# A change to a kernel

A Trainium2 kernel in raw Bass. Each change is traced through the code before it is run; then its result is given, and at the end why.

## The inputs

From the reference program:

~~~python
D_MODEL = 1024
BATCH = 1
SEQ = 512
DEPTH = 1
DEC_BATCH = 8
DEC_SEQ = 4
PAST_LEN = 4096
PAGE_SIZE = 128
RWKV_HEADS = 8
RWKV_HEAD_DIM = 64
RWKV_WIDTH = RWKV_HEADS * RWKV_HEAD_DIM
LORA_W = 64
LORA_A = 64
LORA_V = 32
LORA_G = 128
RWKV_SPLITS = (RWKV_WIDTH, 2 * RWKV_WIDTH, 3 * RWKV_WIDTH, 3 * RWKV_WIDTH + LORA_W, 3 * RWKV_WIDTH + LORA_W + LORA_A)
RWKV_COLS = 3 * RWKV_WIDTH + LORA_W + LORA_A + LORA_G
GN_EPS = RWKV_HEAD_DIM * 1e-5
CONV_WIDTH = 31
CONV_CH = 512
CONV_BUF = CONV_WIDTH - 1
N_MEM = 256
MEM_HEADS = 4
MEM_HEAD_DIM = 128
MEM_WIDTH = MEM_HEADS * MEM_HEAD_DIM
N_BRANCH = 3
OFF_GLU = RWKV_COLS
OFF_Q = OFF_GLU + 2 * CONV_CH
OFF_GATE = OFF_Q + MEM_WIDTH
IN_COLS = OFF_GATE + N_BRANCH * D_MODEL
N_EXPERTS = 128
TOP_K = 8
D_EXPERT = 256
D_SHARED = 256
ROUTED_SCALE = 2.5
MOE_BLOCK = 64
LN_EPS = 1e-5
ALPHA = (2 * DEPTH) ** 0.25
BETA = (8 * DEPTH) ** -0.25
kernel_name = 'rwkv7_conformer_memattn_moe_deepnorm_step'
~~~

The reference program's inputs, by name, type and shape:

~~~text
x_prompt: float32 [1, 512, 1024]
x_sample: float32 [8, 4, 1024]
state_wkv: float32 [1, 8, 8, 64, 64]
state_shift: float32 [1, 8, 1024]
state_conv: float32 [1, 8, 30, 512]
cache_mem_k: float32 [1, 8, 256, 4, 128]
cache_mem_v: float32 [1, 8, 256, 4, 128]
mem_prompt: float32 [1, 256, 1024]
w_in: float32 [1, 1024, 6400]
w_in_vmix: float32 [0, 1024, 32]
mu_shift: float32 [1, 1792]
mu_vmix: float32 [0, 32]
w0: float32 [1, 512]
w_up: float32 [1, 64, 512]
a0: float32 [1, 512]
a_up: float32 [1, 64, 512]
v0: float32 [0, 512]
v_up: float32 [0, 32, 512]
g_up: float32 [1, 128, 512]
k_k: float32 [1, 512]
k_a: float32 [1, 512]
r_k: float32 [1, 8, 64]
lnx_g: float32 [1, 512]
lnx_b: float32 [1, 512]
w_o_a: float32 [1, 512, 1024]
conv_w: float32 [1, 31, 512]
conv_b: float32 [1, 512]
cn_g: float32 [1, 512]
cn_b: float32 [1, 512]
w_o_b: float32 [1, 512, 1024]
w_mem_kv: float32 [1, 1024, 1024]
w_o_c: float32 [1, 512, 1024]
w_out: float32 [1, 1024, 1024]
ln1_g: float32 [1, 1024]
ln1_b: float32 [1, 1024]
ln2_g: float32 [1, 1024]
ln2_b: float32 [1, 1024]
w_router: float32 [1, 1024, 128]
b_router: float32 [1, 128]
w_e1: float32 [1, 128, 1024, 256]
w_e3: float32 [1, 128, 1024, 256]
w_e2: float32 [1, 128, 256, 1024]
w_s1: float32 [1, 1024, 256]
w_s3: float32 [1, 1024, 256]
w_s2: float32 [1, 256, 1024]
~~~

## The kernel

This version passes the check below. Parts that the changes do not touch are left out, as marked.

~~~python
from contextlib import ExitStack
import concourse.bass as bass
from concourse import mybir
F32 = mybir.dt.float32
U32 = mybir.dt.uint32
I32 = mybir.dt.int32
ALU = mybir.AluOpType
ACT = mybir.ActivationFunctionType
AX = mybir.AxisListType
ds = bass.ds
P = 128
D = 1024
KD = D // P
SEQ, BS, TS = 512, 8, 4
SB = TS + 1
NS = BS * SB
NT = SEQ + NS
# ... lines 18 to 20 left out
HD = 64
CH = 64
# ... lines 23 to 41 left out
NTT = len(TILES)
# ... lines 43 to 67 left out
class Memory:
    def __init__(self, nc, ctx):
        self.nc, self.ctx, self.sems = nc, ctx, {}
        self.arena = self.sb("arena", [P, ARENA])
# ... lines 72 to 86 left out
        self.ps = [ctx.enter_context(nc.psum_tensor(f"bank{i}", [P, 512], F32)) for i in range(8)]
# ... lines 88 to 101 left out
    def at(self, offset, *shape):
# ... lines 103 to 106 left out
        v = self.arena[:, offset:offset + n]
# ... lines 108 to 116 left out
def stage_load(nc, m, io):
# ... lines 118 to 141 left out
    with nc.Block() as block:
# ... lines 143 to 168 left out
        def _(pool):
            pool.memset(m.ident[:], 1.0)
            pool.drain()
            pool.affine_select(out=m.ident[:], in_=m.ident[:], compare_op=ALU.is_equal, fill=0.0, base=0,
# ... lines 173 to 190 left out
            pool.affine_select(out=m.fold[0:HD, :], in_=m.fold[0:HD, :], compare_op=ALU.is_equal, fill=0.0, base=0,
                               pattern=[[-1, HD]], channel_multiplier=1)
            pool.affine_select(out=m.fold[HD:P, :], in_=m.fold[HD:P, :], compare_op=ALU.is_equal, fill=0.0, base=0,
                               pattern=[[-1, HD]], channel_multiplier=1)
            pool.drain()
            pool.affine_select(out=m.upper[:, 0, :], in_=m.upper[:, 0, :], compare_op=ALU.is_gt, fill=0.0, base=0,
                               pattern=[[1, P]], channel_multiplier=-1)
            pool.affine_select(out=m.upper[:, 1, :], in_=m.upper[:, 1, :], compare_op=ALU.is_ge, fill=0.0, base=0,
                               pattern=[[1, P]], channel_multiplier=-1)
            pool.affine_select(out=m.lower[:], in_=m.lower[:], compare_op=ALU.is_gt, fill=0.0, base=0,
                               pattern=[[-1, P]], channel_multiplier=1)
            pool.iota(m.slot[:], pattern=[[0, 2], [1, SLOTS]], base=0, channel_multiplier=0, allow_small_or_imprecise_dtypes=True)
            pool.iota(m.row[:], pattern=[[P, NTT]], base=0, channel_multiplier=1, allow_small_or_imprecise_dtypes=True)
            pool.drain()
            pool.affine_select(out=m.valid[:], in_=m.valid[:], compare_op=ALU.is_gt, fill=0.0, base=NS,
                               pattern=[[0, 1]], channel_multiplier=-1)
            pool.drain()
            for j in range(KW):
                for h in range(2):
                    cols = spread[:, h * HD:(h + 1) * HD]
                    pool.affine_select(out=cols, in_=cols, compare_op=ALU.not_equal, fill=1.0, base=-32 * j - 16 * h,
                                       pattern=[[0, HD]], channel_multiplier=1)
                pool.drain()
            for b in range(BS):
                pool.affine_select(out=m.valid[:], in_=m.valid[:], compare_op=ALU.not_equal, fill=0.0, base=-SB * b,
                                   pattern=[[0, 1]], channel_multiplier=1)
                pool.drain()
            pool.sem_inc(s_const, 1)
# ... lines 219 to 302 left out
def piece(q, first, every, count):
    i, rest = divmod(q - first, every)
    return i if rest == 0 and 0 <= i < count else None
def stage_front(nc, m, io):
# ... lines 307 to 327 left out
    up, down, before = m.at(O_UP, KW, SEQ), m.at(O_DOWN, KW, SEQ), cum
# ... lines 329 to 347 left out
    with nc.Block() as block:
# ... lines 349 to 438 left out
        def _(pe):
# ... lines 440 to 578 left out
            def prepare(q):
                for g, (at, bank) in enumerate(LORA_AT):
                    if at == q:
# ... lines 582 to 585 left out
                        if bank == 2:
# ... lines 587 to 593 left out
                        for h, (a, b) in enumerate(halves):
                            mm = pe.matmul(m.ps[bank + h][:, 0:HALF], w_wa[r, j * P:(j + 1) * P], proj[r, T_WA, 1 + a:1 + b],
# ... lines 596 to 605 left out
                for j, (at, bank) in enumerate(OUTGATE_AT):
                    if at == q:
# ... lines 608 to 614 left out
                        for h, (a, b) in enumerate(halves):
                            mm = pe.matmul(m.ps[bank + h][:, 0:HALF], w_g[:, j * P:(j + 1) * P], proj[:, T_G, 1 + a:1 + b],
                                           start=True, stop=True)
                        mm.then_inc(s_g, 1)
                for j, (at, bank) in enumerate(SPREAD_AT):
                    if at == q:
# ... lines 621 to 629 left out
                        for h, (a, b) in enumerate(halves):
                            mm = pe.matmul(m.ps[bank + h][:, 0:HALF], spread[32 * j:32 * j + 32, :],
                                           norm[32 * j:32 * j + 32, a:b], start=True, stop=True)
                        mm.then_inc(s_back, 1)
                for j, (at, bank) in enumerate(BONUS_AT):
                    if at == q:
# ... lines 636 to 640 left out
                        for h, (a, b) in enumerate(halves):
                            mm = pe.matmul(m.ps[bank + h][:, 0:HALF], m.heads[:, :], terms[j % 2][:, a:b], start=True, stop=True)
# ... lines 643 to 664 left out
        def _(act):
            act.sem_inc(s_free, 2)
            def copy_tiles(first, tile, count, func):
                with act.Fori(0, count // 2) as i:
                    for u in range(2):
                        act.wait_ge(s_mm, 2 * i + first + u + 1)
                        act.activation(proj[:, ds(2 * i + tile + u, 1), 1:1 + HALF], m.ps[2 * u][:, 0:HALF], func)
                        act.activation(proj[:, ds(2 * i + tile + u, 1), 1 + HALF:PW], m.ps[2 * u + 1][:, 0:HALF], func)\
                           .then_inc(s_ev, 1)
                        act.wait_ge(s_ev, 2 * i + first + u + 1)
                        act.sem_inc(s_free, 1)
# ... lines 676 to 743 left out
            def prepare(q):
# ... lines 745 to 749 left out
                for g, (at, bank) in enumerate(LORA_AT):
                    if at == q:
                        j, out, vec = g // 2, (rate, agate)[g % 2], (V_W0, V_A0)[g % 2]
                        act.wait_ge(s_lora, g + 1)
                        for h, (a, b) in enumerate(halves):
                            last = act.activation(out[:, j, a:b], m.ps[bank + h][:, 0:HALF], ACT.Sigmoid,
                                                  bias=m.vec[:, vec + j:vec + j + 1])
                        last.then_inc(s_lc, 1)
                for j, (at, bank) in enumerate(OUTGATE_AT):
                    if at == q:
                        act.wait_ge(s_g, j + 1)
                        for h, (a, b) in enumerate(halves):
                            last = act.activation(outg[:, j, a:b], m.ps[bank + h][:, 0:HALF], ACT.Copy)
# ... lines 763 to 799 left out
        def _(dve):
# ... lines 801 to 822 left out
            for j in range(KW):
                cols = sample_cols(conv[:, j, SEQ:NT])
                dve.tensor_scalar(cols, cols, m.vec[:, V_CB + j:V_CB + j + 1], None, ALU.add)
# ... lines 826 to 876 left out
            def spread_product(j, bank):
                dve.wait_ge(s_back, j + 1)
                for h, (a, b) in enumerate(halves):
                    last = dve.tensor_tensor(kkey[:, j, a:b], m.ps[bank + h][:, 0:HALF], kkey[:, j, a:b], ALU.mult)
# ... lines 881 to 888 left out
            def prepare(q):
# ... lines 890 to 920 left out
                for j, (at, bank) in enumerate(SPREAD_AT):
                    if at == q:
                        spread_product(j, bank)
# ... lines 924 to 960 left out
def wkv_programs(m, io):
# ... lines 962 to 965 left out
    up, down, before = m.at(O_UP, KW, SEQ), m.at(O_DOWN, KW, SEQ), m.at(O_BEFORE, KW, NT)
# ... lines 967 to 981 left out
    LEVELS = 6
# ... lines 983 to 987 left out
    s_u, s_un, s_sa, s_sac = sem("rhs_done"), sem("rhs_copied"), sem("sa_done"), sem("sa_copied")
# ... lines 989 to 1016 left out
    def gpsimd(pool):
# ... lines 1018 to 1057 left out
        for t in range(TS):
            sample_step(t)
            pool.drain()
            pool.sem_inc(sem("sample_steps_done"), 1)
# ... lines 1062 to 1074 left out
    def tensor(pe):
# ... lines 1076 to 1079 left out
        def chunk(n, u):
# ... lines 1081 to 1090 left out
            for lv in range(LEVELS):
                for p in range(KW):
# ... lines 1093 to 1103 left out
                    cols = 128 if lv < LEVELS - 2 else 64
                    last = product(out[:, 0:cols], g[:, 2, :], g[:, 0:2].rearrange("p q t -> p (q t)")[:, 0:cols],
# ... lines 1106 to 1112 left out
            for p in range(KW):
                pe.wait_ge(s_r, 20 * n + KW * (LEVELS - 2) + p + 1)
                pe.wait_ge(s_un, 4 * n + p + 1)
                product(a(p)[:, 64:128], grown[LEVELS % 2][:, p, 0, :], rhs[:, p, :], start=True, stop=True).then_inc(s_sa, 1)
# ... lines 1117 to 1130 left out
    def scalar(act):
        def values(n, u):
            act.activation(vvec[u], val[:, :, ds(n * CH, CH)], ACT.Copy).then_inc(s_v, 1)
        def chunk(n, u, more):
            if more:
                values(n + 1, 1 - u)
            for lv in range(LEVELS - 1):
                for p in range(KW):
                    act.wait_ge(s_sq, 24 * n + KW * lv + p + 1)
                    first = 1 if lv < LEVELS - 2 else 2
                    act.activation(grown[(lv + 1) % 2][:, p, first:3].rearrange("p q t -> p (q t)"),
                                   level_bank(p, lv)[:, first * HD:3 * HD], ACT.Copy).then_inc(s_na, 1)
# ... lines 1143 to 1145 left out
            for p in range(KW):
                act.wait_ge(s_sa, 4 * n + p + 1)
                act.activation(sa[:, p, :], a(p)[:, 64:128], ACT.Copy).then_inc(s_sac, 1)
            for p in range(KW):
                act.wait_ge(s_y, 4 * n + p + 1)
                act.activation(yout[:, p, ds(n * CH, CH)], b(p)[:, 0:64], ACT.Copy).then_inc(s_yc, 1)
        act.sem_inc(s_yc, 4)
# ... lines 1153 to 1159 left out
    def vector(dve):
        def vectors(n, u):
            cols = ds(n * CH, CH)
            dve.tensor_tensor(qri[u][:, :, 0, :], kkey[:, :, cols], before[:, :, cols], ALU.mult)
            dve.tensor_tensor(bvec[u], bkey[:, :, cols], up[:, :, cols], ALU.mult)
            dve.tensor_tensor(qri[u][:, :, 1, :], rec[:, :, cols], down[:, :, cols], ALU.mult)
            dve.tensor_tensor(kvec[u], key[:, :, cols], up[:, :, cols], ALU.mult).then_inc(s_bd, 1)
        def chunk(n, u, more):
# ... lines 1168 to 1185 left out
            for p in range(KW):
                dve.tensor_scalar(sdec[:, p, :], state[:, p, :], down[:, p, ds(n * CH + CH - 1, 1)], None, ALU.mult)
            dve.drain()
            for p in range(KW):
                dve.wait_ge(s_st, 4 * n + p + 1)
                dve.wait_ge(s_sa, 4 * n + p + 1)
                dve.scalar_tensor_tensor(out=state[:, p, :], in0=a(p)[:, 128:192],
                                         scalar=down[:, p, ds(n * CH + CH - 1, 1)],
# ... lines 1194 to 1196 left out
        dve.sem_inc(s_sd, 4)
# ... lines 1198 to 1205 left out
O_MERGED = O_KKEY
assert O_MERGED + KD * NT <= O_EXT
def load_w13(sp, m, io, e, buf, sem):
    w = m.at(O_WEXP[buf], 3, 2 * D)
    for x, name in enumerate(("w_e1", "w_e3")):
        src = io[name][0][ds(e, 1)].rearrange("e (p c) n -> p (e c n)", c=KD)
        sp.dma_start(w[:, x, :], src).then_inc(sem, 16)
def load_w2(sp, m, io, e, buf, sem):
    w = m.at(O_WEXP[buf], 3, 2 * D)
    src = io["w_e2"][0][ds(e, 1)].rearrange("e (p c) n -> p (e c n)", c=2)
# ... lines 1216 to 1219 left out
def merge_programs(m, io):
# ... lines 1221 to 1238 left out
    I = KD // 2
# ... lines 1240 to 1243 left out
    def sync(sp):
        def load(x, u, tile):
            b, name, _ = order[x]
            w_o = io[name][0].rearrange("(k p) n -> p k n", p=P)
            sp.dma_start(gw[u], w_in[:, :, ds(tile * P + OFF_GATE + b * D, P)]).then_inc(sem(f"branch_weights_{u}"), 16)
            sp.dma_start(ow[u], w_o[:, :, ds(tile * P, P)]).then_inc(sem(f"branch_weights_{u}"), 16)
# ... lines 1250 to 1345 left out
    def scalar(act):
# ... lines 1347 to 1375 left out
        for j in range(KW):
            last = act.activation(conv[:, j, :], conv[:, j, :], ACT.Silu, scale=m.vec[:, V_CG + j:V_CG + j + 1],
# ... lines 1378 to 1392 left out
    def vector(dve):
        def step(x, i, u):
            s = 8 * x + 2 * i + u
            dst = merged[:, ds(2 * i + u, 1), :].rearrange("p a n -> p (a n)")
# ... lines 1397 to 1403 left out
            dve.sem_inc(s_free, 1)
# ... lines 1405 to 1410 left out
        def finish(j, cols):
            dve.tensor_scalar(yv[:, j, cols], yv[:, j, cols], m.vec[:, V_LG + j:V_LG + j + 1], m.vec[:, V_LB + j:V_LB + j + 1],
                              ALU.mult, ALU.add)
            dve.drain()
            dve.tensor_tensor(yv[:, j, cols], yv[:, j, cols], bonus[:, j, cols], ALU.add)
            dve.drain()
            dve.tensor_tensor(yv[:, j, cols], yv[:, j, cols], outg[:, j, cols], ALU.mult)
            dve.drain()
        y_p, means_p, ysq_p = yv[:, :, 0:SEQ], means[:, :, 0:SEQ], ysq[:, :, 0:SEQ]
        dve.sem_inc(s_free, 2)
# ... lines 1421 to 1470 left out
        dve.sem_inc(sem("rwkv_ready"), 1)
# ... lines 1472 to 1489 left out
O_HT = O_MERGED + KD * NT
O_INFO = O_HT + KD * NT
O_LN = O_INFO + NTT * NEP * 3
assert O_PLACE + NTT * NEP <= O_MERGED and O_LN + 2 * D <= O_TOP
O_SACT = O_MERGED
O_SSAM = O_SACT + 2 * NT
O_SSIL = O_SSAM + 2 * BS * TS
THIRD = NT // 3
O_REST = O_PLACE + NTT * NEP
O_PICK = O_REST + NTT * NE
assert O_PICK + 3 * NE <= O_MERGED
O_SMALLS = O_LN + 2 * D
assert O_SMALLS + 8 * NTT + 32 <= O_TOP
O_OH = O_TOP + 2 * WEXP
O_GATES = O_OH + 2 * NTT * P
assert O_GATES + 4 <= ARENA
O_XG = 2 * WEXP
O_XTE = O_XG + 2 * D
assert O_XTE + 2 * KD * P <= O_WS[0]
O_YG = O_SSIL + 2 * THIRD
O_HE = O_YG + 2 * D
O_SE = O_HE + DE
O_HTE = O_SE + DE
assert O_HTE + DE <= O_HT
O_RES = O_XTE + 2 * KD * P
O_W2S = O_RES + NTT * D
O_ALPHA = O_W2S + 2 * D
O_FOLD32 = O_ALPHA + P
assert O_FOLD32 + BS * TS <= O_PLACE
O_HSAM = O_SSIL
assert O_HSAM + KD * BS * TS <= O_YG
O_CSTAT, O_CJUNK = O_PLACE, O_INFO
PART = 2 * D
O_LOW = ((O_HT, O_HT + PART), (O_WEXP[0], O_WEXP[0] + PART), (O_WEXP[1], O_WEXP[1] + PART),
         (O_WEXP[0] + 2 * PART, O_WEXP[1] + 2 * PART))
O_HIGH = ((O_WEXP[2], O_WEXP[2] + PART), (O_WEXP[3], O_WEXP[3] + PART), (O_WEXP[2] + 2 * PART, O_WEXP[3] + 2 * PART), (O_XG, O_XTE))
O_SPART = O_W2S
assert O_HT + 2 * PART <= O_INFO
RES_ROWS = [P] * (NTT - 1) + [BS * TS]
LAST = (0, 1, 2, NTT - 1, 3)
# ... lines 1530 to 1536 stand in the diff
    lnp, junk, wr = m.at(O_LN, 2, D), m.at(O_JUNK, D), m.at(O_WR, KD, NE)
    ws = [m.at(o, KD, DE) for o in O_WS]
    sact, ssil = m.at(O_SACT, 2, NT), m.at(O_SSIL, 2, THIRD)
    ssam = m.at(O_SSAM, 2, BS * TS)
    stats, score = m.at(O_MSTAT, NTT, 8), m.at(O_SCORE, NTT, NE)
    place, info, bias = m.at(O_PLACE, NTT, NEP), m.at(O_INFO, NTT, NEP, 3), m.at(O_BR, NE)
    picked, counts, rest = m.at(O_OH, NTT, NE), m.at(O_OH + NTT * NE, NTT, NE), m.at(O_REST, NTT, NE)
    sel, rank, gated = (m.at(O_PICK + x * NE, NE) for x in range(3))
    top8, small = m.at(O_SMALLS, NTT, 8), m.at(O_SMALLS + 8 * NTT, 32)
    xg, yg = m.at(O_XG, 2, D), m.at(O_YG, 2, D)
    xt, onehot = m.at(O_XTE, 2, KD, P), m.at(O_OH, 2, NTT, 2, SLOTS)
    hid, sil, hidT, gates = m.at(O_HE, DE), m.at(O_SE, DE), m.at(O_HTE, 2, P), m.at(O_GATES, 4)
    weights = [m.at(o, 3, 2 * D) for o in O_WEXP]
    w13 = [w[:, 0:2, :].rearrange("p x (c n) -> p x c n", c=KD) for w in weights]
    w2 = [w[:, 2, :].rearrange("p (c n) -> p c n", c=2) for w in weights]
    sem = m.sem
    s_pick, s_pos = sem("experts_picked"), sem("queue_places")
    s_z, s_mean, s_sq = sem("z_product"), sem("z_mean"), sem("z_squares")
    s_var, s_dev, s_h = sem("z_variance"), sem("z_deviation"), sem("h_rows_ready")
    s_ht0, s_hc0, s_rt, s_rc = sem("h_turned"), sem("h_turned_copied"), sem("router_done"), sem("router_copied")
    s_sh, s_ss, s_sa = sem("shared_hidden"), sem("shared_silu"), sem("shared_act")
    s_oh, s_slot, s_idx = sem("one_hot_ready"), sem("slots_found"), sem("slot_indices_ready")
    s_in = [sem(f"rows_gathered_{v}") for v in range(2)]
    s_out = [sem(f"rows_scattered_{v}") for v in range(2)]
    s_t, s_xt = sem("pair_rows_turned"), sem("pair_rows_copied")
    s_gu, s_sil, s_hid = sem("pair_products"), sem("pair_silu"), sem("pair_hidden")
    s_ht, s_hc, s_y = sem("hidden_turned"), sem("hidden_copied"), sem("pair_output")
    s_yv, s_ya = sem("output_scaled_vector"), sem("output_scaled_scalar")
    s_w13 = [sem(f"expert_w13_{v}") for v in range(2)]
    s_w2 = [sem(f"expert_w2_{v}") for v in range(2)]
    s_rounds = sem("rounds_known")
    res, w2s, spart = m.at(O_RES, NTT, D), m.at(O_W2S, 2, D), m.at(O_SPART, PART)
    alpha, fold32, hsam = m.at(O_ALPHA, P), m.at(O_FOLD32, BS * TS), m.at(O_HSAM, KD, BS * TS)
    fstats, fjunk = m.at(O_CSTAT, NTT, 8), m.at(O_CJUNK, D)
    s_bp, s_base = sem("base_product"), sem("base_copied")
# ... lines 1572 to 1575 left out
    S = SLOTS
# ... lines 1577 to 1586 left out
    def sync(sp):
# ... lines 1588 to 1592 left out
                sp.wait_ge(s_z, NTT)
                for e in (0, 1):
                    prefetch_expert(sp, m, io, e)
            sp.wait_ge(s_h, i + 1)
            sp.dma_start(io["h_rows"][c0:c0 + n, :], z[0:n, i % 2, :]).then_inc(sem(f"h_rows_out_{i % 2}"), 16)
        for x, name in enumerate(("ln2_g", "ln2_b")):
            sp.dma_start(lnp[:, x, :], io[name][0:1, :].to_broadcast([P, D])).then_inc(sem("ln2_loaded"), 16)
        sp.wait_ge(s_oh, 1)
        sp.dma_start(w2s, io["w_s2"][0].rearrange("(k p) n -> p k n", p=P)).then_inc(sem("shared_down_loaded"), 16)
        count = rounds(sp)
        def load(r, done, v, e):
            sp.wait_ge(s_gu, NP * r + done + 1)
            for t in range(2):
                load_w13(sp, m, io, e + t, 2 * v + t, s_w13[v])
            sp.wait_ge(s_y, NP * r + done + 1)
            for t in range(2):
                load_w2(sp, m, io, e + t, 2 * v + t, s_w2[v])
        with sp.Fori(0, count) as r:
            with sp.Fori(0, NP // 2 - 1) as i:
                for v in range(2):
                    load(r, 2 * i + v, v, 4 * i + 4 + 2 * v)
            with sp.If(r < count - 1):
                for v in range(2):
                    load(r, NP - 2 + v, v, 2 * v)
        routed = io["routed_rows"].rearrange("(t k) d -> t k d", k=TOPK)
        def ranks(i, place, first, s):
            for a in range(2):
                t0 = TILES[i][0] + a * HD
                sp.dma_start(m.arena[:, place[i][a]:place[i][a] + PART],
                             routed[t0:t0 + HD, first:first + 4, :].rearrange("t (x k) d -> x t (k d)", x=2)).then_inc(s[i], 16)
        def low(i):
# ... lines 1624 to 1630 stand in the diff
        low(1)
        low(2)
        sp.wait_ge(s_out[0], (16 * NP // 2) * count + 16)
        low(3)
        sp.wait_ge(s_out[1], (16 * NP // 2) * count + 16)
        for i in range(3):
            high(i)
        sp.wait_ge(s_xt, NP * count + 1)
        sp.dma_start(spart, io["routed_rows"][SEQ * TOPK:NT * TOPK].rearrange("(b y k) d -> b y (k d)", b=BS, k=2)[:, 4:4 * SB])              .then_inc(sem("sample_ranks_loaded"), 16)
        sp.wait_ge(s_in[1], (16 * NP // 2) * count + 16)
        high(3)
        for g, i in enumerate(LAST):
            c0, n = TILES[i]
            sp.wait_ge(s_y_out, g + 1)
            if i < NTT - 1:
                sp.dma_start(io["out_y_p"][0, c0:c0 + n, :], res[:, i, :]).then_inc(sem("outputs_written"), 16)
            else:
                sp.dma_start(io["out_y_s"].rearrange("b t d -> (b t) d"), res[0:BS * TS, i, :])\
                  .then_inc(sem("outputs_written"), 16)
        sp.wait_ge(sem("outputs_written"), 16 * OUT_ALL)
    def gpsimd(pool):
        pool.memset(score[:, NTT - 1, :], 1.0).then_inc(sem("score_zeroed"), 1)
        for x, name in enumerate(("ln1_g", "ln1_b")):
            pool.dma_start(lnp[:, x, :], io[name][0:1, :].to_broadcast([P, D]))\
                .then_inc(sem("ln1_loaded"), 16)
        pool.wait_ge(sem("tile_merged"), KD)
        for i, (c0, n) in enumerate(TILES):
            if i >= 2:
                pool.wait_ge(s_mean, i - 1)
            if i < NTT - 1:
                pool.dma_start(xr[:, i % 2, :], io["x_prompt"][0, c0:c0 + n, :]).then_inc(sem(f"x_again_{i}"), 16)
# ... lines 1662 to 1673 left out
        def gather(g, v, w):
            pool.wait_ge(s_idx, g + 2)
            pool.wait_ge(s_t, g + 1)
            pool.sem_inc(sem("gathers_begun"), 1)
# ... lines 1678 to 1680 left out
        pool.sem_inc(s_t, 2)
# ... lines 1682 to 1684 left out
        with pool.Fori(0, count) as r:
            with pool.Fori(0, NP // 4) as i:
                for u in range(4):
# ... lines 1688 to 1691 left out
                    pool.sem_inc(sem("scatters_begun"), 1)
                    pool.indirect_dma_start(io["routed_rows"][:, :],
                                            bass.IndirectOffsetOnAxis(ap=m.index[:, u, 1:2], axis=0),
                                            yg[:, u % 2, :], None,
                                            bounds_check=NT * TOPK - 1, oob_is_err=False).then_inc(s_out[u % 2], 16)
    def tensor(pe):
        def product(i, ks):
            c0, n = TILES[i]
            if i >= 2 and ks[0] == 0:
                pe.wait_ge(s_mean, i - 1)
            for k in ks:
                if i == 0:
                    pe.wait_ge(sem("tile_merged"), k + 1)
                for h in range(2):
                    mm = pe.matmul(z_bank(i, h), merged[:, k, c0:c0 + n], wout[:, k, h * 512:(h + 1) * 512],
                                   start=(k == 0), stop=(k == KD - 1))
            if ks[-1] == KD - 1:
                mm.then_inc(s_z, 1)
        def turn_h(i):
            c0, n = TILES[i]
            pe.wait_ge(s_h, i + 1)
            if i >= 1:
                pe.wait_ge(s_hc0, i)
            for k in range(KD):
                mm = pe.transpose(m.ps[4 + k // 4][:, (k % 4) * n:(k % 4 + 1) * n], z[0:n, i % 2, k * P:(k + 1) * P],
                                  m.ident[0:n, 0:n])
            mm.then_inc(s_ht0, 1)
        def route(i):
            c0, n = TILES[i]
            pe.wait_ge(s_hc0, i + 1)
            if i >= 2:
                pe.wait_ge(s_rc, i - 1)
# ... lines 1724 to 1743 stand in the diff
            for j in range(2):
                pe.matmul(bank, sact[:, j, cols] if n == P else ssam[:, j, :], w2s[:, j, h * 512:(h + 1) * 512],
                          start=(j == 0), stop=False)
            for k in range(4):
                mm = pe.matmul(bank[:, k * P:(k + 1) * P], hT[:, 4 * h + k, cols] if n == P else hsam[:, 4 * h + k, :], alpha,
                               start=False, stop=(k == 3))
            mm.then_inc(s_bp, 1)
        def fold(i, place, s):
            high = place is O_HIGH
            pe.wait_ge(s[i], 32)
            for h in range(2):
                for k in range(2):
                    for a in range(2):
                        part = m.at(place[i][a], PART)
                        mm = pe.matmul(final_bank(i, h)[a * HD:(a + 1) * HD, :], m.fold[:, :],
                                       part[:, k * D + h * 512:k * D + (h + 1) * 512],
                                       start=(not high and k == 0), stop=(high and k == 1))
            if high:
                mm.then_inc(s_all, 1)
        def find_slots(g, n, v):
            pe.wait_ge(s_oh, g + 1)
            pe.wait_ge(s_idx, g + 1)
            for i in range(NTT):
                mm = pe.matmul(p_slot[:, 0:6], onehot[:, v, i].rearrange("p e s -> p (e s)"),
                               info[:, i, ds(2 * n, 2), :].rearrange("p e x -> p (e x)"), start=(i == 0), stop=(i == NTT - 1))
            mm.then_inc(s_slot, 1)
        def turn(v):
            for c in range(KD):
                mm = pe.transpose(p_turn[c // 4][:, (c % 4) * P:(c % 4 + 1) * P], xg[:, v, c::KD], m.ident[:, :])
            mm.then_inc(s_t, 1)
        first, second = range(KD // 2), range(KD // 2, KD)
        pe.wait_ge(sem("w_out_loaded"), 32)
        product(0, range(KD))
        product(1, range(KD))
        turn_h(0)
        pe.wait_ge(sem("router_loaded"), 16)
        for i in range(2, NTT):
            product(i, first)
            route(i - 2)
            product(i, second)
            turn_h(i - 1)
        route(NTT - 2)
        pe.wait_ge(sem("shared_loaded"), 32)
        pe.wait_ge(s_mean, NTT - 1)
        shared(0, 0)
        turn_h(NTT - 1)
        route(NTT - 1)
        shared(1, 0)
        pe.wait_ge(s_hc0, NTT)
        pe.wait_ge(s_pick, 4)
        pe.matmul(m.ps[4][:, :], m.upper[:, 0, :], picked[:, 0:4, :].rearrange("p a n -> p (a n)"), start=True, stop=False)
        pe.matmul(m.ps[4][:, :], m.ones[:, :], counts[:, 0:4, :].rearrange("p a n -> p (a n)"), start=False, stop=True)\
          .then_inc(s_pos, 1)
        pe.wait_ge(s_pick, NTT)
        pe.matmul(m.ps[5][:, 0:NE], m.upper[:, 0, :], picked[:, 4, :], start=True, stop=False)
        pe.matmul(m.ps[5][:, 0:NE], m.ones[:, :], counts[:, 4, :], start=False, stop=True)
        pe.matmul(m.ps[5][:, NE:2 * NE], m.ones[:, :], counts[:, 4, :], start=True, stop=False)
        pe.matmul(m.ps[5][:, NE:2 * NE], m.ones[:, :], picked[:, 4, :], start=False, stop=True).then_inc(s_pos, 1)
        pe.wait_ge(s_mean, NTT)
        pe.wait_ge(s_rc, NTT - 1)
        shared(0, 1)
# ... lines 1805 to 1816 stand in the diff
                    n = 2 * i + v
                    pe.wait_ge(s_w13[v], (64 * NP // 2) * r + 64 * i + 64)
                    pe.wait_ge(s_xt, NP * r + n + 1)
                    for c in range(KD):
                        for t in range(2):
                            mm = pe.matmul(p_gu[t * S:(t + 1) * S, :], xt[:, v, c, t * S:(t + 1) * S],
                                           w13[2 * v + t][:, :, c, :], start=(c == 0), stop=(c == KD - 1))
                    mm.then_inc(s_gu, 1)
                    pe.wait_ge(s_in[1 - v], (16 * NP // 2) * r + 16 * i + 16 * v + 16)
                    turn(1 - v)
                    pe.wait_ge(s_hid, NP * r + n + 1)
                    for j in range(2):
                        mm = pe.transpose(p_ht[:, j * P:(j + 1) * P], hid[:, j::2], m.ident[:, :])
                    mm.then_inc(s_ht, 1)
                    find_slots(NP * r + n + AHEAD, n + AHEAD, v)
                    pe.wait_ge(s_w2[v], (32 * NP // 2) * r + 32 * i + 32)
                    pe.wait_ge(s_hc, NP * r + n + 1)
                    pe.wait_ge(s_yv, NP * r + n + 1)
                    pe.wait_ge(s_ya, NP * r + n + 1)
                    for j in range(2):
                        for h in range(2):
                            for t in range(2):
# ... lines 1839 to 1857 stand in the diff
        pe.wait_ge(s_hc, NP * count)
        pe.wait_ge(s_yv, NP * count + 1)
        pe.wait_ge(s_ya, NP * count + 1)
        for i in range(NTT - 1):
            fold(i, O_LOW, s_low)
        for i in range(3):
            fold(i, O_HIGH, s_high)
        pe.wait_ge(s_fmean, 1)
        pe.wait_ge(sem("sample_ranks_loaded"), 16)
        for h in range(2):
            for k in range(2):
                mm = pe.matmul(final_bank(NTT - 1, h)[0:BS * TS, :], fold32,
                               spart[:, k * D + h * 512:k * D + (h + 1) * 512], start=(k == 0), stop=(k == 1))
        mm.then_inc(s_all, 1)
        fold(3, O_HIGH, s_high)
    def scalar(act):
        def square(i):
            n = TILES[i][1]
            act.wait_ge(s_mean, i + 1)
            act.activation(junk[0:n, :], z[0:n, i % 2, :], ACT.Square, bias=stats[0:n, i, 3:4], accum_out=stats[0:n, i, 4:5])\
               .then_inc(s_sq, 1)
        def root(i):
            n = TILES[i][1]
            act.wait_ge(s_var, i + 1)
            act.activation(stats[0:n, i, 6:7], stats[0:n, i, 5:6], ACT.Sqrt).then_inc(s_dev, 1)
        def copy_h(i):
            c0, n = TILES[i]
            act.wait_ge(s_ht0, i + 1)
            for g in range(2):
                last = act.activation(hT[:, 4 * g:4 * g + 4, c0:c0 + n],
                                      m.ps[4 + g][:, 0:4 * n].rearrange("p (k n) -> p k n", k=4), ACT.Copy)
            last.then_inc(s_hc0, 1)
        def scores(i):
            n = TILES[i][1]
            act.wait_ge(s_rt, i + 1)
            act.activation(score[0:n, i, :], m.ps[6 + i % 2][0:n, 0:NE], ACT.Sigmoid).then_inc(s_rc, 1)
        def copy_turned(g, v):
            act.wait_ge(s_t, g + 3)
            for x in range(2):
                last = act.activation(xt[:, v, 4 * x:4 * x + 4, :], p_turn[x][:, :].rearrange("p (c s) -> p c s", c=4), ACT.Copy)
            last.then_inc(s_xt, 1)
        for i in range(NTT):
            if i >= 2:
                scores(i - 2)
            if i >= 1:
                copy_h(i - 1)
            square(i)
            root(i)
        scores(NTT - 2)
        copy_h(NTT - 1)
# ... lines 1908 to 1918 stand in the diff
                for u in range(4):
                    n = 4 * i + u
                    act.wait_ge(s_gu, NP * r + n + 1)
                    act.activation(sil, p_gu[:, 0:DE], ACT.Silu).then_inc(s_sil, 1)
                    copy_turned(NP * r + n + 1, 1 - u % 2)
                    act.wait_ge(s_y, NP * r + n + 1)
# ... lines 1925 to 1940 stand in the diff
            act.activation(fjunk[0:n, :], res[0:n, i, :], ACT.Square, bias=st[:, 3:4], accum_out=st[:, 4:5]).then_inc(s_fsq, 1)
            act.wait_ge(s_fvar, g + 1)
            act.activation(st[:, 6:7], st[:, 5:6], ACT.Sqrt).then_inc(s_fdev, 1)
    def vector(dve):
        slot5 = m.slot[:, 0:S].rearrange("p (a e s) -> p a e s", a=1, e=1).to_broadcast([P, NTT, 2, S])
        def one_hot(n, v):
            at = place[:, :, ds(2 * n, 2)].rearrange("p a (e o) -> p a e o", o=1).to_broadcast([P, NTT, 2, S])
            dve.tensor_tensor(onehot[:, v], slot5, at, ALU.is_equal).then_inc(s_oh, 1)
        def slots_out(g, w):
            dve.wait_ge(s_slot, g + 1)
            for t in range(2):
                rows = slice(t * S, (t + 1) * S)
                dve.tensor_copy(gates[rows, w:w + 1], p_slot[rows, 3 * t + 2:3 * t + 3])
                last = dve.tensor_scalar(m.index[rows, w, :], p_slot[rows, 3 * t:3 * t + 2], FAR, None, ALU.add)
# ... lines 1955 to 1961 stand in the diff
        def mean(i):
            n = TILES[i][1]
            x, zi, st = xr[0:n, i % 2, :], z[0:n, i % 2, :], stats[0:n, i, :]
            dve.wait_ge(s_z, i + 1)
            dve.wait_ge(sem(f"x_again_{i}"), 16 if i < NTT - 1 else 16 * (1 + TS))
            if i >= 2:
                dve.wait_ge(sem(f"h_rows_out_{i % 2}"), 16 * (i // 2))
                dve.wait_ge(s_ht0, i - 1)
            for h in range(2):
                cols = slice(h * 512, (h + 1) * 512)
                dve.scalar_tensor_tensor(out=zi[:, cols], in0=x[:, cols], scalar=ALPHA, in1=z_bank(i, h),
                                         op0=ALU.mult, op1=ALU.add, accum_out=st[:, h:h + 1])
            dve.drain()
            dve.tensor_tensor(st[:, 2:3], st[:, 0:1], st[:, 1:2], ALU.add)
            dve.drain()
            dve.tensor_scalar(st[:, 3:4], st[:, 2:3], -1.0 / D, None, ALU.mult).then_inc(s_mean, 1)
        def norm(i):
            n = TILES[i][1]
            zi, st = z[0:n, i % 2, :], stats[0:n, i, :]
            dve.wait_ge(s_sq, i + 1)
            dve.tensor_scalar(st[:, 5:6], st[:, 4:5], 1.0 / D, LN_EPS, ALU.mult, ALU.add).then_inc(s_var, 1)
            dve.scalar_tensor_tensor(out=zi, in0=zi, scalar=st[:, 3:4], in1=lnp[0:n, 0, :], op0=ALU.add, op1=ALU.mult)
            dve.wait_ge(s_dev, i + 1)
            dve.reciprocal(st[:, 7:8], st[:, 6:7])
            dve.drain()
            dve.scalar_tensor_tensor(out=zi, in0=zi, scalar=st[:, 7:8], in1=lnp[0:n, 1, :], op0=ALU.mult, op1=ALU.add)\
               .then_inc(s_h, 1)
        def pick(i):
            dve.wait_ge(s_rc, i + 1)
            dve.tensor_tensor(sel, score[:, i, :], bias, ALU.add)
            dve.drain()
# ... lines 1993 to 2024 left out
        for i in range(NTT):
            if i >= 2:
                pick(i - 2)
            mean(i)
            if i >= 2:
                weigh(i - 2)
            norm(i)
        dve.sem_inc(s_yv, 1)
        dve.sem_inc(s_idx, 1)
        pick(NTT - 2)
        weigh(NTT - 2)
        pick(NTT - 1)
        weigh(NTT - 1)
        dve.wait_ge(s_pos, 1)
        dve.tensor_tensor(place[:, 0:4, 0:NE], m.ps[4][:, :].rearrange("p (a n) -> p a n", a=4), rest[:, 0:4, :], ALU.add)
        dve.wait_ge(s_pos, 2)
        dve.tensor_tensor(place[:, 4, 0:NE], m.ps[5][:, 0:NE], rest[:, 4, :], ALU.add)
        dve.drain()
        one_hot(0, 0)
        dve.tensor_copy(info[:, :, NE:NEP, :], info[:, :, 0:NEP - NE, :])
        one_hot(1, 1)
        slots_out(0, 0)
        most, more = small[:, 24:25], small[:, 25:26]
        dve.tensor_reduce(most, m.ps[5][:, NE:2 * NE], AX.X, ALU.max)
        dve.tensor_scalar(place[:, :, NE:NEP], place[:, :, 0:NEP - NE], -float(S), None, ALU.add)
        dve.drain()
        dve.tensor_scalar(top8[:, 0, 0:MAX_ROUNDS - 1], m.slot[:, 1:MAX_ROUNDS], float(SLOTS), most, ALU.mult, ALU.is_lt)
        dve.drain()
        dve.tensor_reduce(more, top8[:, 0, 0:MAX_ROUNDS - 1], AX.X, ALU.add)
        dve.drain()
        dve.tensor_scalar(m.rounds[:, :], more, 1.0, None, ALU.add).then_inc(s_rounds, 1)
# ... lines 2056 to 2068 stand in the diff
        with dve.Fori(0, count) as r:
            with dve.Fori(0, NP // 4) as i:
                for u in range(4):
                    n = 4 * i + u
                    one_hot(n + AHEAD, u % 2)
                    dve.wait_ge(s_sil, NP * r + n + 1)
                    dve.tensor_tensor(hid, p_gu[:, DE:2 * DE], sil, ALU.mult).then_inc(s_hid, 1)
                    dve.wait_ge(s_ht, NP * r + n + 1)
                    dve.tensor_copy(hidT.rearrange("p j s -> p (j s)"), p_ht[:, 0:2 * P]).then_inc(s_hc, 1)
                    dve.wait_ge(s_out[u % 2], (16 * NP // 2) * r + 32 * i + 16 * (u // 2) + 16)
                    slots_out(NP * r + n + AHEAD, (u + AHEAD) % 4)
# ... lines 2080 to 2102 stand in the diff
                dve.wait_ge(s_in[v], (16 * NP // 2) * r + 16 * NP // 2 + 16)
            dve.tensor_scalar(place, place, -float(S), None, ALU.add)
            dve.drain()
        def final_mean(g, i):
            n, st, zi = RES_ROWS[i], fstats[0:RES_ROWS[i], i, :], res[0:RES_ROWS[i], i, :]
            dve.wait_ge(s_all, g + 1)
            for h in range(2):
                cols = slice(h * 512, (h + 1) * 512)
                dve.scalar_tensor_tensor(out=zi[:, cols], in0=zi[:, cols], scalar=1.0, in1=final_bank(i, h)[0:n, :],
                                         op0=ALU.mult, op1=ALU.add, accum_out=st[:, h:h + 1])
            dve.drain()
            dve.tensor_tensor(st[:, 2:3], st[:, 0:1], st[:, 1:2], ALU.add)
            dve.drain()
            dve.tensor_scalar(st[:, 3:4], st[:, 2:3], -1.0 / D, None, ALU.mult).then_inc(s_fmean, 1)
        def final_norm(g, i):
            n, st, zi = RES_ROWS[i], fstats[0:RES_ROWS[i], i, :], res[0:RES_ROWS[i], i, :]
            dve.wait_ge(s_fsq, g + 1)
            dve.tensor_scalar(st[:, 5:6], st[:, 4:5], 1.0 / D, LN_EPS, ALU.mult, ALU.add).then_inc(s_fvar, 1)
            dve.scalar_tensor_tensor(out=zi, in0=zi, scalar=st[:, 3:4], in1=lnp[0:n, 0, :], op0=ALU.add, op1=ALU.mult)
            dve.wait_ge(s_fdev, g + 1)
            dve.reciprocal(st[:, 7:8], st[:, 6:7])
            dve.drain()
            dve.scalar_tensor_tensor(out=zi, in0=zi, scalar=st[:, 7:8], in1=lnp[0:n, 1, :], op0=ALU.mult, op1=ALU.add)\
               .then_inc(s_y_out, 1)
        dve.wait_ge(sem("ln2_loaded"), 32)
        for g, i in enumerate(LAST):
            final_mean(g, i)
            final_norm(g, i)
    return sync, gpsimd, tensor, scalar, vector
def stage_wkv_to_experts(nc, m, io):
    wkv_sync, wkv_gpsimd, wkv_tensor, wkv_scalar, wkv_vector = wkv_programs(m, io)
# ... lines 2134 to 2217 left out
~~~

## The check

Each version is built for the chip and then run in the instruction-level simulator with its race detector on. The run must end, and the outputs must be finite and agree with the reference within bounds. A version can fail by a data race, a semaphore race, a deadlock, NaN or inf, wrong values, a read of memory that it has not written, or a refusal by the build. The simulator fills memory that was never written with NaN and refuses most reads of bytes that still belong to an earlier tile.

## Change 1, to the kernel above

~~~diff
--- before.py
+++ after.py
@@ -1530,7 +1530,7 @@
 ABSENT = 4096.0
 MAX_ROUNDS = (BS * TS + SEQ + SLOTS - 1) // SLOTS
 NP = NE // 2
-EARLY_GROUPS = ((0, 0, 3), (0, 1, 7))
+EARLY_GROUPS = ((0, 0, 3), (0, 1, 7), (0, 2, 6))
 def mix_programs(m, io):
     merged, hT = m.at(O_MERGED, KD, NT), m.at(O_HT, KD, NT)
     wout, xr, z = m.at(O_WOUT, KD, D), m.at(O_XROWS, 2, D), m.at(O_LNZ, 2, D)
@@ -1624,7 +1624,7 @@
             ranks(i, O_LOW, 0, s_low)
         def high(i):
             ranks(i, O_HIGH, 4, s_high)
-        sp.wait_ge(s_base, 2 * NTT + 13)
+        sp.wait_ge(s_base, 2 * NTT + 17)
         sp.wait_ge(s_out[1], (16 * NP // 2) * count)
         low(0)
         sp.wait_ge(s_xt, NP * count)
@@ -1724,20 +1724,20 @@
             for k in range(KD):
                 mm = pe.matmul(m.ps[6 + i % 2][0:n, 0:NE], hT[:, k, c0:c0 + n], wr[:, k, :], start=(k == 0), stop=(k == KD - 1))
             mm.then_inc(s_rt, 1)
-        def shared_half(x, j, first, bank):
+        def shared_half(x, j, first, base, bank):
             for k in range(KD):
                 mm = pe.matmul(m.ps[bank][:, x * THIRD:(x + 1) * THIRD], ws[x][:, k, j * P:(j + 1) * P],
-                               m.arena[:, ds(first + O_HT + k * NT, THIRD)], start=(k == 0), stop=(k == KD - 1))
+                               m.arena[:, ds(first + (base + k * NT), THIRD)], start=(k == 0), stop=(k == KD - 1))
             return mm
         def shared(x, g):
             j, third, bank = EARLY_GROUPS[g]
-            mm = shared_half(x, j, third * THIRD, bank)
+            mm = shared_half(x, j, third * THIRD, O_HT, bank)
             if x == 1:
-                mm.then_inc(s_sh, 1)
-        def shared_late(j, first, done):
-            pe.wait_ge(s_sa, done)
-            shared_half(0, j, first, 7)
-            shared_half(1, j, first, 7).then_inc(s_sh, 1)
+                mm.then_inc(s_sh, 1 + g // 2)
+        def shared_late(i):
+            pe.wait_ge(s_sa, i + 3)
+            shared_half(0, 1, i * THIRD, O_HT - 4 * THIRD, 7)
+            shared_half(1, 1, i * THIRD, O_HT - 4 * THIRD, 7).then_inc(s_sh, 1)
         def base(t, h):
             n, cols = RES_ROWS[t], slice(t * P, (t + 1) * P)
             bank = m.ps[7][0:n, :]
@@ -1805,12 +1805,15 @@
         find_slots(0, 0, 0)
         shared(1, 1)
         find_slots(1, 1, 1)
+        pe.wait_ge(s_rc, NTT)
+        shared(0, 2)
+        shared(1, 2)
         count = rounds(pe)
         pe.wait_ge(s_in[0], 16)
         turn(0)
         pe.wait_ge(s_sa, 1)
         pe.wait_ge(sem("shared_down_loaded"), 16)
-        pe.sem_inc(s_bp, 12)
+        pe.sem_inc(s_bp, 16)
         with pe.Fori(0, count) as r:
             with pe.Fori(0, NP // 2) as i:
                 for v in range(2):
@@ -1839,19 +1842,16 @@
                                 mm = pe.matmul(p_y[h][t * S:(t + 1) * S, :], hidT[:, j, t * S:(t + 1) * S],
                                                w2[2 * v + t][:, j, h * 512:(h + 1) * 512], start=(j == 0), stop=(j == 1))
                     mm.then_inc(s_y, 1)
-                    with pe.If((NP // 2) * r + i < 11):
+                    with pe.If((NP // 2) * r + i < 13):
                         if v == 0:
-                            with pe.If(i < 3):
-                                shared_late(1, i * THIRD, i + 2)
-                        else:
-                            with pe.If(i < 4):
-                                with pe.If(i > 2):
-                                    shared_late(0, 2 * THIRD, 5)
-                        with pe.If(i > 5):
+                            with pe.If(i < 7):
+                                with pe.If(i > 3):
+                                    shared_late(i)
+                        with pe.If(i > 7):
                             pe.wait_ge(s_base, 2 * i + (v + 1))
                             for t in range(NTT):
-                                with pe.If(i < 7 + t):
-                                    with pe.If(i > 5 + t):
+                                with pe.If(i < 9 + t):
+                                    with pe.If(i > 7 + t):
                                         base(t, v)
         pe.wait_ge(s_idx, NP * count + 3)
         pe.wait_ge(s_xt, NP * count + 1)
@@ -1908,11 +1908,12 @@
         scores(NTT - 1)
         def shared_gate(g, bank):
             act.wait_ge(s_sh, g + 1)
-            act.activation(ssil[:, g % 2, :], m.ps[bank][:, 0:THIRD], ACT.Silu).then_inc(s_ss, 1)
+            act.activation(ssil[:, g % 2, :], m.ps[bank][:, 0:THIRD], ACT.Silu).then_inc(s_ss, 1 + g // 2)
         shared_gate(0, 3)
         act.sem_inc(s_ya, 1)
         copy_turned(0, 0)
         shared_gate(1, 7)
+        shared_gate(2, 6)
         count = rounds(act)
         with act.Fori(0, count) as r:
             with act.Fori(0, NP // 4) as i:
@@ -1925,16 +1926,15 @@
                     act.wait_ge(s_out[u % 2], (16 * NP // 2) * r + 32 * i + 16 * (u // 2) + 16)
                     act.activation(yg[:, u % 2, 512:D], p_y[1][:, :], ACT.Copy, scale=gates[:, u:u + 1]).then_inc(s_ya, 1)
                     if u == 0:
-                        with act.If((NP // 4) * r + i < 2):
-                            act.wait_ge(s_sh, 2 * i + 3)
-                            act.activation(ssil[:, 0, :], m.ps[7][:, 0:THIRD], ACT.Silu).then_inc(s_ss, 1)
+                        with act.If((NP // 4) * r + i < 4):
+                            with act.If(i > 1):
+                                act.wait_ge(s_sh, 2 * i + 1)
+                                act.activation(ssil[:, 1, :], m.ps[7][:, 0:THIRD], ACT.Silu).then_inc(s_ss, 1)
                     if u == 2:
-                        with act.If((NP // 4) * r + i < 1):
-                            shared_gate(3, 7)
-                    if u == 3:
-                        with act.If((NP // 4) * r + i < 2):
-                            with act.If(i > 0):
-                                shared_gate(5, 7)
+                        with act.If((NP // 4) * r + i < 3):
+                            with act.If(i > 1):
+                                act.wait_ge(s_sh, 6)
+                                act.activation(ssil[:, 0, :], m.ps[7][:, 0:THIRD], ACT.Silu).then_inc(s_ss, 1)
         for g, i in enumerate(LAST):
             n, st = RES_ROWS[i], fstats[0:RES_ROWS[i], i, :]
             act.wait_ge(s_fmean, g + 1)
@@ -1955,7 +1955,8 @@
             last.then_inc(s_idx, 1)
         def shared_product(g, j, cols, bank):
             dve.wait_ge(s_ss, g + 1)
-            dve.tensor_tensor(sact[:, j, cols], m.ps[bank][:, THIRD:2 * THIRD], ssil[:, g % 2, :], ALU.mult).then_inc(s_sa, 1)
+            dve.tensor_tensor(sact[:, j, cols], m.ps[bank][:, THIRD:2 * THIRD], ssil[:, g % 2, :], ALU.mult)\
+               .then_inc(s_sa, 5 if g == 2 else 1)
         def third(x):
             return slice(x * THIRD, (x + 1) * THIRD)
         den, scale, rows8 = small[:, 0:NTT], small[:, 8:8 + NTT], small[:, 16:16 + NTT]
@@ -2056,13 +2057,14 @@
         slots_out(1, 1)
         shared_product(0, 0, third(0), 3)
         shared_product(1, 0, third(1), 7)
+        shared_product(2, 0, third(2), 6)
         def shared_samples():
             dve.drain()
             for j in range(2):
                 dve.tensor_copy(ssam[:, j, :].rearrange("p (b t) -> p b t", b=BS), sample_cols(sact[:, j, SEQ:NT]))
             for k in range(KD):
                 last = dve.tensor_copy(hsam[:, k, :].rearrange("p (b t) -> p b t", b=BS), sample_cols(hT[:, k, SEQ:NT]))
-            last.then_inc(s_base, 13)
+            last.then_inc(s_base, 17)
         dve.tensor_scalar(alpha, m.ident[:, :], ALPHA, None, ALU.mult)
         dve.tensor_reduce(fold32, m.ident[:, :].rearrange("p (n x) -> p n x", x=4), AX.X, ALU.add)
         count = rounds(dve)
@@ -2080,23 +2082,24 @@
                     dve.wait_ge(s_y, NP * r + n + 1)
                     dve.tensor_scalar(yg[:, u % 2, 0:512], p_y[0][:, :], gates[:, u:u + 1], None, ALU.mult)\
                        .then_inc(s_yv, 1)
-                    with dve.If((NP // 4) * r + i < (6 if u < 2 else 5)):
+                    with dve.If((NP // 4) * r + i < (7 if u < 2 else 6)):
                         if u == 0:
-                            with dve.If(i < 2):
-                                dve.wait_ge(s_ss, 2 * i + 3)
-                                dve.tensor_tensor(m.arena[:, ds(2 * THIRD * i + O_SACT + NT, THIRD)], m.ps[7][:, THIRD:2 * THIRD],
-                                                  ssil[:, 0, :], ALU.mult).then_inc(s_sa, 1)
+                            with dve.If(i < 4):
+                                with dve.If(i > 1):
+                                    dve.wait_ge(s_ss, 2 * i + 1)
+                                    dve.tensor_tensor(m.arena[:, ds(2 * THIRD * i + (O_SACT + NT - 4 * THIRD), THIRD)],
+                                                      m.ps[7][:, THIRD:2 * THIRD], ssil[:, 1, :], ALU.mult).then_inc(s_sa, 1)
+                                with dve.If(i > 2):
+                                    shared_samples()
                         if u == 2:
-                            with dve.If(i < 1):
-                                shared_product(3, 1, third(1), 7)
-                        if u == 3:
-                            with dve.If(i < 2):
-                                with dve.If(i > 0):
-                                    shared_product(5, 0, third(2), 7)
-                                    shared_samples()
-                        with dve.If(i > 2):
+                            with dve.If(i < 3):
+                                with dve.If(i > 1):
+                                    dve.wait_ge(s_ss, 6)
+                                    dve.tensor_tensor(sact[:, 1, third(1)], m.ps[7][:, THIRD:2 * THIRD], ssil[:, 0, :], ALU.mult)\
+                                       .then_inc(s_sa, 1)
+                        with dve.If(i > 3):
                             dve.wait_ge(s_bp, 4 * i + (u + 1))
-                            dve.tensor_copy(m.arena[:, ds(2 * D * i + (O_RES - 6 * D + 512 * u), 512)], m.ps[7][:, :])\
+                            dve.tensor_copy(m.arena[:, ds(2 * D * i + (O_RES - 8 * D + 512 * u), 512)], m.ps[7][:, :])\
                                .then_inc(s_base, 1)
             for v in range(2):
                 dve.wait_ge(s_out[v], (16 * NP // 2) * r + 16 * NP // 2 + 16)
~~~

### Trace

1. The hunks, in order.
 - `EARLY_GROUPS` gains (0, 2, 6): third 2 of j=0, in PSUM bank 6.
 - sync: the `s_base` wait goes from 2·NTT+13 to 2·NTT+17.
 - PE functions: `shared_half` takes a base. `shared` increments `s_sh` by `1 + g // 2`. `shared_late(i)` does j=1 only, in bank 7.
 - PE prologue: a wait `s_rc >= NTT`, then `shared(0, 2)` and `shared(1, 2)`. `s_bp` is preset to 16.
 - PE loop: late groups at i=4..6 with v=0. `base` runs at i=8..12.
 - Scalar prologue: `shared_gate(2, 6)` writes `ssil[:, 0]`, with `s_ss` weighted.
 - Scalar loop: late gates at i=2 (u=0, u=2) and i=3 (u=0).
 - Vector: `shared_product(2, ..., 6)` adds 5 to `s_sa`. `shared_samples` adds 17 to `s_base`. Late products move, and base copies run at i=4..6.

2. Sizes: NT = 512+40 = 552, THIRD = 184, NP = 64, NTT = 5. PE trip i, v is pair n = 2i+v; Scalar and Vector trip i, u is n = 4i+u.

3. `s_sh`: groups 0, 1, 2 add 1, 1, 2, giving 1, 2, 4; late groups give 5, 6, 7. Scalar waits 1, 2, 3 in the prologue. In the loop, i=2 u=0 waits 2·2+1 = 5, i=2 u=2 waits 6, and i=3 u=0 waits 7. The PE late groups at i=4, 5, 6 with v=0 are n=8, 10, 12, which are exactly those trips. The counts agree.

4. `s_ss`: 1, 2, 4, then 5, 6, 7. Vector waits 1, 2, 3, then 5, 6, 7 in the same trips. `s_sa`: 1, 2, then 7, then 8, 9, 10. PE waits `i + 3` = 7, 8, 9 before late groups 4, 5, 6, so bank 7 is released by the preceding product each time. No cycle: PE at n=8 waits for a prologue value, and PE at n=10 waits for the product Vector does at its n=8, after a `s_y` already produced. For r ≥ 1, (NP//4)·r + i ≥ 16, so all the guards are off.

5. Addresses. Late moving operand: `first + (base + k * NT)` = O_HT + (i−4)·184 + 552k, so thirds 0, 1, 2 for i=4, 5, 6. Vector destination: 368·i + O_SACT + 552 − 736. For i=2 it is O_SACT+552, which is j=1 third 0; for i=3 it is O_SACT+920, which is j=1 third 2. Third 1 is written at i=2, u=2. All six parts of `sact` get written.

6. Base. PE base t runs at i=8+t for both v and waits `s_base >= 2i+v+1`: 17 at first, which `shared_samples` supplies at Vector i=3, u=0 (n=12, before n=16). Each copy adds one, so the last wait, at i=12 v=1, is 26, after nine copies. The final value is 27 = 2·5+17, as sync waits. `s_bp`: 16 preset, first base gives 17 = 4·4+0+1. Last copy at i=6 u=1 needs 26 = 16+10. Destination 2D·i + O_RES − 8D + 512u: i=4 u=0 is O_RES, i=6 u=1 is O_RES+4D+512. All correct.

7. `res` starts at O_RES = O_XTE+2·KD·P, and the assert puts `O_WS[0]` at or above that, so the base copies may overlay the shared weights. The last late group is PE i=6 and base begins at i=8, after `s_base >= 17`. That value comes after a product that needs `s_sh` 7, so the weights are read before they are overwritten. Closed.

8. `hsam` sits at O_SSIL and has 8·32 = 256 columns, so it covers `ssil[:, 0]` and 72 columns of `ssil[:, 1]`. The last reader is the i=3 product just ahead on Vector, and `shared_samples` begins with `dve.drain()`. The last Scalar write of `ssil` is behind `s_ss` 7, which that product waited for. Closed.

9. Bank 6. `route(4)` used it, and `s_rc >= NTT` orders `shared(0, 2)` after Scalar's read of the scores. The next user depends on the `p_*` assignments, which are left out. After `s_hid >= 1`, Vector has passed product 2, so `p_ht` or `p_y` there would be safe; `p_gu`, `p_turn` or `p_slot` would not. This stays undecided.

10. `ssil` in the prologue. `shared_gate(g, bank)` writes `ssil[:, g % 2, :]`, so gates 0 and 2 both write `ssil[:, 0, :]`. `shared_product(0, 0, third(0), 3)` reads `ssil[:, 0, :]` on Vector. Does anything hold gate 2 until that read has finished?
 - Scalar before gate 2: gate 0 (`s_sh >= 1`), `copy_turned(0, 0)` (`s_t >= 3`), gate 1 (`s_sh >= 2`), gate 2 (`s_sh >= 3`). None waits on `s_sa`.
 - `s_sh` 4 comes from PE `shared(1, 2)`. PE's prior waits include `s_rc >= NTT`, `s_mean`, `s_pick`, `s_oh >= 2` and `s_idx >= 2`. Vector meets the last two with `one_hot(1, 1)` and `slots_out(0, 0)`, both before product 0 in program order.
 - PE's `s_sa >= 1` comes later, after `turn(0)`, and Scalar takes nothing from beyond it.

11. The other path is `s_t >= 3`: Pool's preset 2 plus `turn(0)`, which waits `s_in[0] >= 16`, set by gather 0. That gather waits `s_idx >= 2`, again `slots_out(0, 0)`. Even a wait on gather 1 would mean `s_idx >= 3`, which is `slots_out(1, 1)`, still ahead of product 0. `rounds(pe)` depends on `s_rounds`, set earlier still. Some lines of Pool's gather are left out, but the printed signals Vector raises from product 0 onward before its loop are `s_sa` alone, and no printed Scalar path consumes one before gate 2.

12. In the version before the change, the second write of `ssil[:, 0]` waited for `s_sh >= 3`, which PE raised only after `shared_late(1, 0, 2)` had waited `s_sa >= 2`. That chain covered product 0's read. The early group removes it. The Trainium skill's architecture page says engines run independently and synchronize only through semaphores, so the program position on two queues orders nothing. Completion of product 0 and the start of gate 2 are unordered.

13. In practice the gather's latency probably leaves Vector time to finish, so values may come out right; a race detector, however, looks for an ordering and finds none. The semaphore counts, the addresses and the base phase all hold. The unordered write of `ssil[:, 0, :]` by gate 2 against product 0's read is met in the prologue, before any loop trip. The undecided bank 6 would be the same kind of fault. The forecast is a data race.

Verdict before the run: it fails with a data race (chance of passing: 13 in 100).

### Result

The version failed with a data race.

~~~text
RaceCondition: Single-core race (core 0)
WRITE(arena) without proper synchronization with prior op READ(arena) which is DVE instruction #911, but this WRITE is only synchronized with DVE instructions through #906.
Prior Instruction I-8666 : DVE TensorTensor wait:S[shared_silu]>=1 out=[dt.float32@arena_set+25418:[[51976, 128], [1, 184]]] in=[dt.float32@bank3_set+184:[[512, 128], [1, 184]], dt.float32@arena_set+26586:[[51976, 128], [1, 184]]] op=AluOpType.mult  update:S[shared_act]++1
Current Instruction I-7443 : ACT Activation out=[dt.float32@arena_set+26586:[[51976, 128], [1, 184]]] in=[dt.float32@bank6_set:[[512, 128], [1, 184]], 0, 1, 0] func=ActivationFunctionType.Silu  update:S[shared_silu]+=2
~~~

## Trying a fix

Step 10 found this: the current ACT write at arena 26586 is gate 2, from bank 6, adding 2 to `shared_silu`; the prior DVE read #911 is product 0, from bank 3. Scalar has seen Vector through #906 only, so it needs `s_sa >= 1`.

~~~diff
--- before.py
+++ after.py
@@ -1914,4 +1914,5 @@
         copy_turned(0, 0)
         shared_gate(1, 7)
+        act.wait_ge(s_sa, 1)
         shared_gate(2, 6)
         count = rounds(act)
~~~

Product 0 raises `s_sa` on completion, so gate 2 now follows its read. Product 0 needs only gate 0 and earlier signals, so no cycle forms; later `s_sa` increments come from Vector, behind the counted one. The late gates are covered by PE's waits for 7, 8, 9. Bank 6 remains the main risk: its next user rests on left-out assignments, though `p_ht` or `p_y` is likely. Chance of passing: 85 in 100.

The patched version passed the check.

The run confirms that `act.wait_ge(s_sa, 1)` before `shared_gate(2, 6)` cures the fault and hides no second one that the check can see; the patched version was not run on a chip. The early third group stays. What goes is gate 2's freedom to overlap product 0. PE's existing `pe.wait_ge(s_sa, 1)`, moved ahead of `shared(1, 2)`, would by the code order the same pair through `s_sh`; that variant was not run.

## Why change 1 failed

The deciding rule comes from the code together with the Trainium skill's architecture page: engines run independently and are ordered only by semaphores. Before the change, PE's `s_sa >= 2` in `shared_late` held back the `s_sh` count that the second write of `ssil[:, 0, :]` waited for. Gate 2's count is raised without that wait, so a chip could overwrite the gate values before product 0 reads them; not run.

The trace in hindsight. The forecast of the trace was right. Step 10 decided it, with step 11 closing the other path and step 12 naming the wait that the change removed. The address agrees as well: O_SACT 25418 plus 2·552 plus 2·32 is 26586. Step 9 rested on left-out bank assignments. The patched version keeps bank 6 and its uses and passed, so the check finds no fault there; the same pass supports the counts and addresses of steps 3 to 6. Step 13's remark on gather latency is a guess that no run tested.

To carry over. When work moves and reuses a slot of a buffer, check that each write to the slot is still ordered, directly or through another engine, after every read of the value it replaces.
